# A change to a kernel

A Trainium2 kernel in Tile for eight cores. Each change is traced through the code before it is run; then its result is given, and at the end why.

## The inputs

From the reference program:

~~~python
D_MODEL = 1024
BATCH = 1
SEQ = 256
DEPTH = 2
GRID_W = 64
CTX_LEN = 256
HEAD_DIM = 64
NA_HEADS = 4
WIN_H = 8
WIN_W = 16
GQA_Q_HEADS = 8
GQA_KV_HEADS = 2
GQA_GROUP = GQA_Q_HEADS // GQA_KV_HEADS
MLA_HEADS = 4
MLA_Q_RANK = 256
MLA_KV_RANK = 128
MLA_NOPE_DIM = 64
MLA_ROPE_DIM = 32
MLA_V_DIM = 64
ROPE_THETA = 10000.0
Q_BLOCK = 128
N_BRANCHES = 3
FFN_DIM = 2816
N_EXPERTS = 8
TOP_K = 2
EXPERT_DIM = 2816
EXPERT_ROW_BLOCK = 256
NORM_EPS = 1e-6
N_DENSE = (DEPTH + 1) // 2
N_MOE = DEPTH // 2
NA_WIDTH = NA_HEADS * HEAD_DIM
GQA_WIDTH = GQA_Q_HEADS * HEAD_DIM
MLA_WIDTH = MLA_HEADS * MLA_V_DIM
KV_SIZES = (NA_WIDTH, NA_WIDTH, GQA_KV_HEADS * HEAD_DIM, GQA_KV_HEADS * HEAD_DIM, MLA_KV_RANK, MLA_ROPE_DIM)
Q_SIZES = (NA_WIDTH, GQA_WIDTH, MLA_Q_RANK)
KV_WIDTH = sum(KV_SIZES)
Q_WIDTH = sum(Q_SIZES)
GATE_WIDTH = N_BRANCHES * D_MODEL
IN_WIDTH = KV_WIDTH + Q_WIDTH + GATE_WIDTH
NA_SCALE = HEAD_DIM ** -0.5
GQA_SCALE = HEAD_DIM ** -0.5
~~~

The reference program's inputs, by name, type and shape, before any split over the cores:

~~~text
x: bfloat16 [1, 256, 1024]
c: bfloat16 [1, 1024]
ctx: bfloat16 [1, 256, 1024]
c_ctx: bfloat16 [1024]
w_ada: bfloat16 [2, 1024, 6144]
b_ada: bfloat16 [2, 6144]
norm_mix: bfloat16 [2, 1024]
norm_ffn: bfloat16 [2, 1024]
w_in: bfloat16 [2, 1024, 5024]
q_norm_gqa: bfloat16 [2, 64]
k_norm_gqa: bfloat16 [2, 64]
q_lora_norm: bfloat16 [2, 256]
kv_lora_norm: bfloat16 [2, 128]
w_uq: bfloat16 [2, 256, 384]
w_ukv: bfloat16 [2, 128, 512]
rpb: bfloat16 [2, 4, 15, 31]
w_o_na: bfloat16 [2, 256, 1024]
w_o_gqa: bfloat16 [2, 512, 1024]
w_o_mla: bfloat16 [2, 256, 1024]
w_out: bfloat16 [2, 1024, 1024]
w_ffn_gu: bfloat16 [1, 1024, 5632]
w_ffn_dn: bfloat16 [1, 2816, 1024]
w_router: bfloat16 [1, 1024, 8]
w_moe_gu: bfloat16 [1, 8, 1024, 5632]
w_moe_dn: bfloat16 [1, 8, 2816, 1024]
norm_final: bfloat16 [1024]
~~~

## The kernel

This version passes the check below. Parts that the changes do not touch are left out, as marked.

~~~python
import numpy as np
import concourse.bass as bass
import concourse.tile as tile
from concourse import mybir
F32 = mybir.dt.float32
F16 = mybir.dt.float16
BF = mybir.dt.bfloat16
I32 = mybir.dt.int32
ALU = mybir.AluOpType
ACT = mybir.ActivationFunctionType
AX = mybir.AxisListType
ALL8 = ("core_a", "core_b", "hbm")
GROUPS = [list(range(8))]
EPS = 1e-6
HID = 2816
HC = HID // 8
def input_shard_spec():
    return {
        "x": (None, ALL8, None),
        "ctx": (None, ALL8, None),
        "w_ffn_dn": (None, ALL8, None),
        "w_moe_gu": (None, ALL8, None, None),
        "w_moe_dn": (None, ALL8, None, None),
    }
def _rope_angles(half, pos):
    n_freq = half // 2
    inv = np.power(np.float32(10000.0), -np.arange(n_freq, dtype=np.float32) / np.float32(n_freq)).astype(np.float32)
    rows = (pos // 64).astype(np.float32)
    cols = (pos % 64).astype(np.float32)
    return np.concatenate([rows[:, None] * inv, cols[:, None] * inv], axis=-1).astype(np.float32)
def _tables():
# ... lines 32 to 35 left out
    for c in range(8):
# ... lines 37 to 56 left out
        mask[c] = np.tile(np.where(ok, 0.0, -1e30)[::-1], (4, 1))
# ... lines 58 to 61 left out
def kernel(tc, ins, outs):
    nc = tc.nc
    tab_d = nc.inline_tensor(_tables(), name="core_tab")
    id_d = nc.inline_tensor(np.eye(128, dtype=mybir.dt.np(BF)), name="id_tab")
    bo = np.zeros((128, 128), np.float32)
    bo[:64, :64] = 1.0 / 64
# ... lines 68 to 83 left out
    sp = es.enter_context(tc.sbuf_pool(name="sp", bufs=1))
    pp = es.enter_context(tc.psum_pool(name="pp", bufs=8))
    def ps():
        return pp.tile([128, 512], F32, name="ps", tag="ps")
    wz = cp.tile([128, 512], BF, name="wz")
    nc.vector.memset(wz[:], 0.0)
    def warm(n):
        p = ps()
        for _ in range(n):
            nc.tensor.matmul(p[:], lhsT=wz[:, 0:128], rhs=wz[:], start=True, stop=True)
    onet = cp.tile([128, 1], F32, name="onet")
    nc.vector.memset(onet[:], 1.0)
    epst = cp.tile([128, 1], F32, name="epst")
    nc.vector.memset(epst[:], EPS)
    def log_set():
        tc.keep_in_program_order(nc.scalar.preload_act_table_set("natural_log_exp_and_others"))
    def rsqrt_act(out, ms_psum, tmp):
        nc.scalar.activation(tmp, ms_psum, ACT.Ln, bias=epst[:])
        nc.scalar.activation(out, tmp, ACT.Exp, scale=-0.5)
    pid = nc.sync.partition_id()
    def chunk():
        return wp.tile([128, 4096], BF, name="wc", tag="wc")
    hold = [None]
    def ld(out, src):
        i = nc.sync.dma_start(out, src)
        if hold[0] is not None:
            tc.add_manual_dep(i.ins, hold[0].ins.name, mybir.DependencyInfo(mybir.DependencyClass.Sync, mybir.DependencyReason.DATA), reason="load window")
        return i
    def load_k(src, cols):
        t = chunk()
        v = t[:, 0:8 * cols].rearrange("p (k c) -> p k c", k=8)
        ld(v, src.rearrange("(k p) c -> p k c", p=128))
        return v
    def load_gates(l):
        return load_k(ins["w_in"][l][:, bass.ds(pid * 384 + 1952, 384)], 384)
    def load_wq_misc(l):
        wuq = cp.tile([128, 2, 384], BF, name="wuq", tag="wuq")
        wukv = cp.tile([128, 512], BF, name="wukv", tag="wukv")
        ld(wukv[:], ins["w_ukv"][l])
        ld(wuq[:], ins["w_uq"][l].rearrange("(k p) c -> p k c", p=128))
        return wuq, wukv
    def wq_chunk(l, i):
        return load_k(ins["w_in"][l][:, 512 * i:512 * i + (416 if i == 3 else 512)], 416 if i == 3 else 512)
    def load_wo_only(l):
        wo = []
        for hf in range(2):
            t = chunk()
            v = t[:].rearrange("p (k c) -> p k c", k=8)
            for nm, a0 in (("w_o_na", 0), ("w_o_mla", 2)):
                ld(v[:, a0:a0 + 2, :], ins[nm][l][:, 512 * hf:512 * hf + 512].rearrange("(k p) c -> p k c", p=128))
            for j in range(2):
                ld(v[64 * j:64 * j + 64, 4:8, :], ins["w_o_gqa"][l][256 * j:256 * j + 256, 512 * hf:512 * hf + 512].rearrange("(i p) c -> p i c", p=64))
            wo.append(v)
        return wo
    def load_wout(l):
        return [load_k(ins["w_out"][l][:, 512 * hf:512 * hf + 512], 512) for hf in range(2)]
    def load_wo(l):
        return load_wo_only(l), load_wout(l)
    def load_moe(i):
        tag = {3: "hha", 7: "X2", 8: "X4"}.get(i)
        t = chunk() if tag is None else sp.tile([128, 4096], BF, name="wcx", tag=tag)
# ... lines 145 to 155 left out
    def load_ffn():
        wg = load_k(ins["w_ffn_gu"][0][:, bass.ds(pid * HC, HC)], HC)
        wu = load_k(ins["w_ffn_gu"][0][:, bass.ds(pid * HC + HID, HC)], HC)
        wdt = chunk()
        wd = wdt[:, 0:3072].rearrange("p (j c) -> p j c", j=3)
        ld(wd[:, 0:2, :], ins["w_ffn_dn"][0][0:256, :].rearrange("(j p) c -> p j c", p=128))
        ld(wd[0:96, 2, :], ins["w_ffn_dn"][0][256:352, :])
        return wg, wu, wd
    crow = cp.tile([34, 128], BF, name="crow")
    idb = cp.tile([128, 128], BF, name="idb")
    xin = sp.tile([64, 1024], BF, name="xin", tag="xa")
# ... lines 167 to 175 left out
    rowt = cp.tile([10, 128], BF, name="rowt")
# ... lines 177 to 180 left out
    tab = cp.tile([128, 520], F32, name="tab")
# ... lines 182 to 185 left out
    cst = cp.tile([128, 5, 128], F32, name="cst")
# ... lines 187 to 189 left out
    o1024 = cp.tile([128, 128], F32, name="o1024")
    nc.vector.memset(o1024[:], 1.0 / 1024)
    o256 = cp.tile([128, 128], F32, name="o256")
    nc.gpsimd.memset(o256[:], 1.0 / 256)
    o128 = cp.tile([128, 128], F32, name="o128")
    nc.gpsimd.memset(o128[:], 1.0 / 128)
    warm(6)
    psr = pp.tile([128, 128], BF, name="psr", tag="ps")
    nc.tensor.transpose(psr[:, 0:34], crow[:], idb[0:34, 0:34])
    cpar = cp.tile([128, 34], F32, name="cpar")
    nc.vector.tensor_copy(cpar[:], psr[:, 0:34])
    th = sp.tile([128, 16], F32, name="cth")
    nc.scalar.activation(th[:], cpar[:, 0:16], ACT.Tanh, scale=0.5)
    nc.vector.tensor_scalar(th[:], th[:], 0.5, 0.5, ALU.mult, ALU.add)
    sil = sp.tile([128, 16], F32, name="sil")
    nc.vector.tensor_tensor(sil[:], th[:], cpar[:, 0:16], ALU.mult)
    cv = cp.tile([128, 8, 4], F16, name="cv")
# ... lines 207 to 210 left out
    def ada(w_views, nch, pt, brow, name):
# ... lines 212 to 219 left out
        m0 = sp.tile([128, nch, 4], F32, name=f"m0{name}")
        nc.vector.tensor_copy(m0[:], pv)
        m1 = cp.tile([128, nch, 2], F32, name=f"m1{name}")
        nc.vector.tensor_tensor(m1[:], m0[:, :, 0:2], m0[:, :, 2:4], ALU.add)
        nc.vector.tensor_tensor(m1[:], m1[:], pt[:, brow:brow + nch].unsqueeze(2).to_broadcast([128, nch, 2]), ALU.add)
        allm = cp.tile([128, 8, nch * 2], F32, name=f"all{name}")
# ... lines 226 to 231 left out
    def rms_stats(NT):
        sq = sp.tile([128, 8, 64], F32, name="sq", tag="sq")
        p = ps()
        sk = sp.tile([128, 2, 64], F32, name="sk", tag="sk")
        for h in range(2):
            nc.scalar.activation(sq[:, 4 * h:4 * h + 4, 0:NT], xT[:, 4 * h:4 * h + 4, 0:NT], ACT.Square)
            nc.vector.tensor_reduce(sk[:, h, 0:NT], sq[:, 4 * h:4 * h + 4, 0:NT].rearrange("p k t -> p t k"), axis=AX.X, op=ALU.add)
            nc.tensor.matmul(p[:, 0:NT], lhsT=o1024[:], rhs=sk[:, h, 0:NT], start=(h == 0), stop=(h == 1))
        rstd = sp.tile([128, 64], F32, name="rstd", tag="rstd")
        rsqrt_act(rstd[:, 0:NT], p[:, 0:NT], rstd[:, 0:NT])
        return rstd
    def rms_mod(A, B, NT, rstd=None, low=True):
        G = NT // 32
        xa = sp.tile([128, 8, 64], F32, name="xa", tag="xa")
        t = sp.tile([128, 8, 64], F32, name="h32", tag="h32")
        hh = sp.tile([128, 8, 64], F16, name="hh", tag="hh")
        hl = sp.tile([128, 8, 64], F16, name="hl", tag="hl") if low else None
        def gv(z, h0):
            return z[:, h0:h0 + 4, 0:NT].rearrange("p k (g t) -> p k g t", g=G)
        def bc(m, h0):
            return m[:, h0:h0 + 4, 0:G].unsqueeze(3).to_broadcast([128, 4, G, 32])
# ... lines 253 to 270 left out
    xT = cp.tile([128, 8, 64], F32, name="xT")
    psx = pp.tile([128, 8, 64], BF, name="psx", tag="ps")
# ... lines 273 to 276 left out
    psr2 = pp.tile([128, 128], BF, name="psr2", tag="ps")
    nc.tensor.transpose(psr2[:, 0:10], rowt[:], idb[0:10, 0:10])
    par = cp.tile([128, 10], F32, name="par")
# ... lines 280 to 286 left out
    rowt2 = cp.tile([34, 128], BF, name="rowt2")
    idf = cp.tile([128, 128], F32, name="idf")
    nc.gpsimd.tensor_copy(idf[:], idb[:])
    idh = cp.tile([128, 128], F16, name="idh")
    nc.gpsimd.tensor_copy(idh[:], idb[:])
    rvb = cp.tile([128, 128], BF, name="rvb")
    nc.gpsimd.tensor_copy(rvb[:], cst[:, 4, :])
    rpbt, biasb = [], []
    def load_rpb(l):
        t = cp.tile([128, 4, 64], BF, name=f"rpb{l}")
        for h in range(4):
            off0 = l * 1860 + h * 465 + 7 * 31 + 15 - 31
            src = bass.AP(ins["rpb"][:].tensor if hasattr(ins["rpb"][:], "tensor") else ins["rpb"],
                          off0 - (pid // 2) * 31 - (pid % 2) * 32, [[1, 32], [31, 4], [1, 64]])
            ld(t[32 * h:32 * h + 32], src)
        rpbt.append(t)
    def make_bias(l):
        b = cp.tile([128, 256], BF, name=f"biasb{l}")
        nc.gpsimd.tensor_tensor(
            b[:].rearrange("p (t r c) -> p t r c", t=2, r=8),
            rpbt[l][:].rearrange("p a (r t c) -> p t (a r) c", r=2, t=2),
            maskt.rearrange("p (t r c) -> p t r c", t=2, r=8), ALU.add)
        biasb.append(b)
    par2 = cp.tile([128, 34], F32, name="par2")
    def load_par2():
        ld(rowt2[0:16, :], ins["norm_ffn"].rearrange("l (k p) -> (l k) p", p=128))
        ld(rowt2[16:24, :], ins["norm_final"].rearrange("(k p) -> k p", p=128))
        ld(rowt2[24:28, :], ins["b_ada"][0, bass.ds(pid * 512 + 2048, 512)].rearrange("(k p) -> k p", p=128))
        ld(rowt2[28:34, :], ins["b_ada"][1, bass.ds(pid * 768, 768)].rearrange("(k p) -> k p", p=128))
    def make_par2():
        psr3 = pp.tile([128, 128], BF, name="psr3", tag="ps")
        nc.tensor.transpose(psr3[:, 0:34], rowt2[:], idb[0:34, 0:34])
        nc.vector.tensor_copy(par2[:], psr3[:, 0:34])
    def make_A(gains, sc, name):
        a = cp.tile([128, 8, 2], F32, name=name)
        nc.vector.scalar_tensor_tensor(a[:], sc, 1.0, gains.unsqueeze(2).to_broadcast([128, 8, 2]), ALU.add, ALU.mult)
        return a[:]
    ropes = []
    for l in range(2):
        Cg = cp.tile([128, 2, 64], F32, name=f"Cg{l}")
        Sg = cp.tile([128, 2, 64], F32, name=f"Sg{l}")
        sw = ps()
        nc.tensor.matmul(sw[:, 0:2], lhsT=permg, rhs=par[:, 6 + l:10 + l - 1 + (1 - l):2], start=True, stop=True)
        gsw = sp.tile([128, 2], F32, name="gsw", tag="gsw")
        nc.vector.tensor_copy(gsw[:], sw[:, 0:2])
# ... lines 332 to 335 left out
        if l == 0:
            rmq = cp.tile([96, 2, 64], F32, name="rmq")
            nc.vector.tensor_scalar(rmq[:], rm, float(96 ** -0.5), None, ALU.mult)
        ropes.append((Cg, Sg))
    warm(14)
    NS = 256
    iot = cp.tile([128, NS], F32, name="iot")
    nc.gpsimd.iota(iot[:], pattern=[[1, NS]], base=0, channel_multiplier=0, allow_small_or_imprecise_dtypes=True)
    oneb = cp.tile([128, 128], BF, name="oneb")
    nc.gpsimd.memset(oneb[:], 1.0)
    upb = cp.tile([128, 128], BF, name="upb")
    nc.gpsimd.tensor_copy(upb[:], upper)
    mods = {}
    for l in range(2):
        NT = 64 if l == 0 else 32
        NG = NT // 32
        NV = 2 if l == 0 else 1
# ... lines 353 to 356 left out
        def wcol(k, c0, n):
            t, o = c0 // 512, c0 % 512
            assert o + n <= 512
            return wq[t][:, k, o:o + n]
        Cg, Sg = ropes[l]
        _, hh, hl = rms_mod(A1, B1, 64, rstd0 if l == 0 else None)
        GD = F32
        hha = sp.tile([128, 8, 8, NT], F16, name="hha", tag="hha")
# ... lines 365 to 376 left out
        def proj(out, col_fn, NTk):
            for v, hx in enumerate((hh, hl)):
                for k in range(8):
                    nc.tensor.matmul(out, lhsT=col_fn(k), rhs=hx[:, k, 0:NTk], start=(v == 0 and k == 0), stop=(v == 1 and k == 7))
        cs = sp.tile([128, 3, 64], F32, name="cs", tag="cs")
        csq = sp.tile([128, 3, 64], F32, name="csq", tag="csq")
        crs = sp.tile([128, 128], F32, name="crs", tag="crs")
        cn = sp.tile([128, 3, 64], F32, name="cn", tag="cn")
        chi = sp.tile([128, 3, 64], F16, name="chi", tag="chi")
        clo = sp.tile([128, 3, 64], F16, name="clo", tag="clo")
        krs = sp.tile([96, 64], F32, name="krs", tag="krs")
        def latent(psc_v, a0, a1, n, ones, gcol, rcol):
            nc.scalar.copy(cs[:, a0:a1, 0:n], psc_v)
            nc.scalar.activation(csq[:, a0:a1, 0:n], psc_v, ACT.Square)
            pss = ps()
            for i in range(a0, a1):
                nc.tensor.matmul(pss[:, 0:n], lhsT=ones[:], rhs=csq[:, i, 0:n], start=(i == a0), stop=(i == a1 - 1))
            cr = crs[:, rcol:rcol + n]
            rsqrt_act(cr, pss[:, 0:n], cr)
            for d in (chi, cn):
                for i in range(a0, a1):
                    nc.vector.scalar_tensor_tensor(d[:, i, 0:n], cs[:, i, 0:n], par[:, gcol + i - a0:gcol + i - a0 + 1], cr, ALU.mult, ALU.mult)
            nc.vector.tensor_tensor(clo[:, a0:a1, 0:n], cn[:, a0:a1, 0:n], chi[:, a0:a1, 0:n], ALU.subtract)
# ... lines 400 to 403 left out
        gs = sp.tile([128, 5, 64], F32, name="gs", tag="gs")
        gsq = sp.tile([128, 5, 64], F32, name="gsq", tag="gsq")
        grs = sp.tile([128, 5, 64], F32, name="grs", tag="grs")
        ga = sp.tile([128, 5, 64], F32, name="ga", tag="ga")
        gb = sp.tile([128, 5, 64], F32, name="gb", tag="gb")
        G = sp.tile([128, 2, 4, 32], F32, name="G", tag="G")
        KG = sp.tile([128, 64], F32, name="KG", tag="KG")
        def gnorm(src, a0, a1, n, ti):
# ... lines 412 to 415 left out
            p1v = p1[:, 0:w * n].rearrange("p (a t) -> p a t", a=w)
            nc.tensor.matmul(p1v, lhsT=bones, rhs=gsq[:, a0:a1, 0:n], start=True, stop=True)
            p2 = ps()
            p2v = p2[:, 0:w * n].rearrange("p (a t) -> p a t", a=w)
            nc.tensor.matmul(p2v, lhsT=permg, rhs=gs[:, a0:a1, 0:n], start=True, stop=True)
            rsqrt_act(grs[:, a0:a1, 0:n], p1v, grs[:, a0:a1, 0:n])
            nc.vector.tensor_tensor(ga[:, a0:a1, 0:n], gs[:, a0:a1, 0:n], Cg[:, ti, 0:n].unsqueeze(1).to_broadcast([128, w, n]), ALU.mult)
# ... lines 423 to 432 left out
        QN = sp.tile([64, 4, 64], F32, name="QN", tag="QN")
        KN = sp.tile([64, 4, 64], F32, name="KN", tag="KN")
# ... lines 435 to 439 left out
        pskr = ps()
        nc.tensor.matmul(pskr[64:96, 0:64], lhsT=permm[64:96, 64:96], rhs=krs[64:96, :], start=True, stop=True)
        kr1 = sp.tile([96, 64], F32, name="kr1", tag="kr1")
        nc.vector.tensor_tensor(kr1[64:96, :], krs[64:96, :], rm[64:96, 0, :], ALU.mult)
        kr2 = sp.tile([96, 64], F32, name="kr2", tag="kr2")
        nc.vector.tensor_tensor(kr2[64:96, :], pskr[64:96, 0:64], rm[64:96, 1, :], ALU.mult)
        vsb = sp.tile([64, NV, 640], F16, name="vsb", tag="vsb")
# ... lines 447 to 452 left out
        def vstore(src, c0, c1):
            nc.scalar.copy(vsb[:, 0, c0:c1], src)
            if NV == 2:
                nc.vector.tensor_tensor(vsb[:, 1, c0:c1], src, vsb[:, 0, c0:c1], ALU.subtract)
        vstore(psv[0:64, 0:384], 0, 384)
        wgt = wgate_next
        gf = sp.tile([128, 8, 3, NT], GD, name="gf", tag="X3")
        def gate_tile(b):
            pg_ = ps()
            pgv = pg_[:, 0:8 * NT].rearrange("p (r t) -> p r t", r=8)
            for k in range(8):
                nc.tensor.matmul(pgv, lhsT=wgt[:, k, 128 * b:128 * b + 128], rhs=hha[:, :, k, :], start=(k == 0), stop=(k == 7))
            nc.vector.tensor_scalar(gf[:, :, b, :], pgv, -80.0, None, ALU.max)
        def gates_finish():
# ... lines 467 to 474 left out
            gate = sp.tile([128, 8, 3, NT], GD, name="gate", tag="gate")
# ... lines 476 to 484 left out
        for h in range(4):
            nc.tensor.matmul(psm[0:64, 64 * h:64 * h + 64], lhsT=wukv[:, 128 * h:128 * h + 64], rhs=chi[:, 0, :], start=True, stop=False)
            nc.tensor.matmul(psm[0:64, 64 * h:64 * h + 64], lhsT=wukv[:, 128 * h:128 * h + 64], rhs=clo[:, 0, :], start=False, stop=True)
        psvm = ps()
        wv = wukv[:].rearrange("p (h c) -> p h c", h=4)[:, :, 64:128]
        nc.tensor.matmul(psvm[0:64, 0:256], lhsT=chi[:, 0, :], rhs=wv, start=True, stop=False)
        mup_last = nc.tensor.matmul(psvm[0:64, 0:256], lhsT=clo[:, 0, :], rhs=wv, start=False, stop=True)
        vstore(psvm[0:64, 0:256], 384, 640)
        KM = sp.tile([96, 4, 64], F32, name="KM", tag="KM")
        nc.scalar.copy(KM[0:64], psm[0:64, 0:256].rearrange("p (h t) -> p h t", h=4))
        nc.vector.tensor_tensor(KM[64:96], kr1[64:96, :].unsqueeze(1).to_broadcast([32, 4, 64]), kr2[64:96, :].unsqueeze(1).to_broadcast([32, 4, 64]), ALU.add)
        KGa = sp.tile([128, 8, 64], F32, name="KGa", tag="KGa")
        KNa = sp.tile([64, 8, 256], F32, name="KNa", tag="X2")
        KMa = sp.tile([96, 8, 256], F32, name="KMa", tag="X1")
        Va = sp.tile([128, 4, NV, 640], F16, name="Va", tag="X4")
# ... lines 500 to 566 left out
        qms = sp.tile([96, 4, 64], F32, name="qms", tag="qms")
        nc.scalar.copy(qms[:, :, 0:NT], psqv)
        psq2 = ps()
        psq2v = psq2[0:96, 0:4 * NT].rearrange("p (h t) -> p h t", h=4)
        nc.tensor.matmul(psq2v, lhsT=permm[0:96, 0:96], rhs=qms[:, :, 0:NT], start=True, stop=True)
        QM = sp.tile([96, 4, 64], F32, name="QM", tag="QM")
        qm2 = sp.tile([96, 4, 64], F32, name="qm2", tag="qm2")
# ... lines 574 to 582 left out
        y = sp.tile([128, 8, 64], F16, name="y", tag="qm2")
        yl = sp.tile([128, 8, 64], F16, name="yl", tag="KN")
        ys2 = [y, yl][0:NV]
        py = [ps() for _ in range(NG)]
        def scores(g, grp):
# ... lines 588 to 591 left out
            S = ps()
            if grp[0] == "G":
                j = int(grp[1])
                kv = KGa[:].rearrange("d r (t p) -> d t r p", p=16)[64 * j:64 * j + 64, t0:4]
                nc.tensor.matmul(S[:, 0:nk], lhsT=G[64 * j:64 * j + 64, g].rearrange("p a t -> p (a t)"), rhs=kv, start=True, stop=True)
            else:
                Q, Ka, rws = (QN, KNa, 64) if grp == "N" else (QM, KMa, 96)
                nb = grp == "N" and g == 0
                for h in range(4):
                    kv = Ka[:].rearrange("d r (h t p) -> d h t r p", h=4, p=16)[0:rws, h, t0:4]
                    nc.tensor.matmul(S[32 * h:32 * h + 32, 0:nk], lhsT=Q[0:rws, h, q0:q0 + 32], rhs=kv, start=True, stop=not nb, skip_group_check=nb)
                if nb:
                    nc.tensor.matmul(S[:, 0:256], lhsT=rvb[:], rhs=biasb[l][:], start=False, stop=True, skip_group_check=True)
            nmx = sp.tile([128, 1], F32, name="nmx", tag="nmx", bufs=4)
            nc.vector.tensor_reduce(nmx[:], S[:, 0:nk], axis=AX.X, op=ALU.max, negate=True)
            P = sp.tile([128, 512], F16, name="P", tag="PP", bufs=4)
            rs = sp.tile([128, 1], F32, name="rs", tag="rs", bufs=4)
            nc.scalar.activation(P[:, 0:nk], S[:, 0:nk], ACT.Exp, bias=nmx[:], accum_out=rs[:])
            ri = sp.tile([128, 1], F32, name="ri", tag="ri", bufs=4)
            nc.vector.reciprocal(ri[:], rs[:])
            dg = sp.tile([128, 2, 128], F16, name="dg", tag="dg", bufs=4)
# ... lines 613 to 616 left out
        def transposed(it, n):
            g, grp, nt, P, dg = it
            pt = ps()
            for t in range(nt):
                for v in range(NV):
                    nc.tensor.matmul(pt[:, 128 * t:128 * t + 128], lhsT=P[:, 128 * t:128 * t + 128], rhs=dg[:, v, :], start=(v == 0), stop=(v == NV - 1))
            PT = sp.tile([128, 4, 128], F16, name="PT", tag="PT", bufs=3)
            nc.scalar.copy(PT[:, 0:nt, :], pt[:, 0:128 * nt].rearrange("p (t r) -> p t r", t=nt))
            return g, grp, nt, PT
# ... lines 626 to 638 left out
        def gather_y(b):
            for g in range(NG):
                q0 = 32 * g
                if b == 1:
                    views = [(slice(0, 128), slice(4, 8), py[g][:, 0:128].rearrange("p (a q) -> p a q", a=4))]
                else:
                    o, k0 = (128, 0) if b == 0 else (256, 2)
                    views = [(slice(64 * hp, 64 * hp + 64), slice(k0, k0 + 2), py[g][64 * hp:64 * hp + 64, o:o + 128].rearrange("p (a h q) -> p a h q", a=2, h=2)[:, :, hp, :]) for hp in range(2)]
                for r, kk, src in views:
                    nc.scalar.copy(y[r, kk, q0:q0 + 32], src)
                    if NV == 2:
                        nc.vector.tensor_tensor(yl[r, kk, q0:q0 + 32], src, y[r, kk, q0:q0 + 32], ALU.subtract)
        mb = {}
        mh = sp.tile([128, 8, 64], F16, name="mh", tag="qms")
        ml = sp.tile([128, 8, 64], F16, name="ml", tag="hl")
        mhl = [mh, ml][0:NV]
        def out_proj(b):
            a0, a1 = ((0, 2), (4, 8), (2, 4))[b]
            po = ps()
            pov = po[:].rearrange("p (f t) -> p f t", f=8)
            for f in range(8):
                for kk in range(a0, a1):
                    for yi, yy in enumerate(ys2):
                        nc.tensor.matmul(pov[:, f, 0:NT], lhsT=wo[f // 4][:, kk, 128 * (f % 4):128 * (f % 4) + 128], rhs=yy[:, kk, 0:NT], start=(kk == a0 and yi == 0), stop=(kk == a1 - 1 and yi == NV - 1))
            m = sp.tile([128, 8, 64], F32, name="mb", tag=("sq", "xa", "rt")[b])
            for h0 in (0, 4):
                fs = slice(h0, h0 + 4)
                nc.vector.tensor_tensor(m[:, fs, 0:NT], gate[:].rearrange("p r i t -> p (r i) t")[:, 8 * b + h0:8 * b + h0 + 4, :], pov[:, fs, 0:NT], ALU.mult)
                if b == 2:
                    nc.gpsimd.tensor_tensor(m[:, fs, 0:NT], m[:, fs, 0:NT], mb[1][:, fs, 0:NT], ALU.add)
                if b == 0:
                    nc.vector.tensor_tensor(mh[:, fs, 0:NT], m[:, fs, 0:NT], mb[2][:, fs, 0:NT], ALU.add)
                    if NV == 2:
                        pass
            if b == 0 and NV == 2:
                for h0 in (0, 4):
                        fs = slice(h0, h0 + 4)
                        nc.vector.tensor_tensor(m[:, fs, 0:NT], m[:, fs, 0:NT], mb[2][:, fs, 0:NT], ALU.add)
                        nc.vector.tensor_tensor(ml[:, fs, 0:NT], m[:, fs, 0:NT], mh[:, fs, 0:NT], ALU.subtract)
            mb[b] = m
        items = [(g, grp) for grps in (("G0", "G1"), ("M",), ("N",)) for g in range(NG) for grp in grps]
        done = {}
        for b, grps in ((1, ("G0", "G1")), (2, ("M",)), (0, ("N",))):
            done[max(i for i, it in enumerate(items) if it[1] in grps)] = b
        sc_q, pt_q, todo = [], [], []
        for n in range(len(items) + 3):
            if n < len(items):
                sc_q.append(scores(*items[n]))
            if l == 0 and n == 2:
                make_par2()
                mods[0] = ada([(wada_b, 512)], 4, par2, 24, "b")
                hold[0] = trig[0]
                wout = load_wout(0)
                wffn = load_ffn()
                w1a = load_k(ins["w_ada"][1][:, bass.ds(pid * 768, 512)], 512)
                w1b = load_k(ins["w_ada"][1][:, bass.ds(pid * 768 + 512, 256)], 256)
                wq_n = [wq_chunk(1, i) for i in (1, 0)]
            if 2 <= n <= len(items) + 1:
                pt_q.append(transposed(sc_q[n - 2], n))
            if todo:
                out_proj(todo.pop())
            if n >= 3:
                values(pt_q[n - 3])
                if n - 3 in done:
                    gather_y(done[n - 3])
                    todo.append(done[n - 3])
        if l == 1:
            wmoe += [load_moe(i) for i in (7, 8)]
        log_set()
        warm(3)
        out_proj(todo.pop())
        pw = ps()
        pwv = pw[:].rearrange("p (f t) -> p f t", f=8)
        nc.tensor.matmul(pw[:], lhsT=wz[:, 0:128], rhs=wz[:], start=True, stop=True)
        for mi, mm in enumerate(mhl):
            for f in range(8):
                for kk in range(8):
                    nc.tensor.matmul(pwv[:, f, 0:NT], lhsT=wout[f // 4][:, kk, 128 * (f % 4):128 * (f % 4) + 128], rhs=mm[:, kk, 0:NT], start=False, stop=(kk == 7 and mi == NV - 1), skip_group_check=True)
        if l == 0:
            g1, sh2, sc2, g2 = (mods[0][:, 8 * i:8 * i + 8, :] for i in range(4))
        else:
            g1, sh2, sc2, g2 = (mods[1][:, 16 + 8 * i:24 + 8 * i, :] for i in range(4))
        def resid(pv, gt, f0, f1):
            n = f1 - f0
            t = sp.tile([128, 4, 64], F32, name="rt", tag="rt2", bufs=2)
            tv = t[:, 0:n, 0:NT].rearrange("p k (g t) -> p k g t", g=NG)
            nc.vector.tensor_tensor(tv, pv.rearrange("p k (g t) -> p k g t", g=NG), gt[:, f0:f1, 0:NG].unsqueeze(3).to_broadcast([128, n, NG, 32]), ALU.mult)
            nc.vector.tensor_tensor(xT[:, f0:f1, 0:NT], xT[:, f0:f1, 0:NT], t[:, 0:n, 0:NT], ALU.add)
        for h0 in (0, 4):
            resid(pwv[:, h0:h0 + 4, 0:NT], g1, h0, h0 + 4)
        A2 = make_A(par2[:, 8 * l:8 + 8 * l], sc2, f"A2{l}")
        h2, h2hi, _ = rms_mod(A2, sh2, NT, low=False)
        if l == 0:
            h2h = h2hi[:].rearrange("p k t -> p (k t)")
            h2a = sp.tile([128, 8, 512], F16, name="h2a", tag="X2")
            with tc.collective(replica_groups=GROUPS, shared_outs=[h2a[:]], sems=1) as cc:
                (r,) = cc.sems
                cc.remote_dma_broadcast_einops(h2a[:], h2h, remote_sem=r, repeat="R p f -> S p R f")
                cc.wait_inc(r, 16, acquire=[h2a[:]])
                hold[0] = cc.last_trigger
            wg, wu, wd = wffn
            wq = [wq_n[1], wq_n[0], None, wq_chunk(1, 3)]
            wq[2] = wq_chunk(1, 2)
            wuq, wukv = load_wq_misc(1)
            wgate_next = load_gates(1)
            wo_next = load_wo_only(1)
            mods[1] = ada([(w1a, 512), (w1b, 256)], 6, par2, 28, "c")
            warm(14)
            acts = sp.tile([128, 3, 512], F16, name="acts", tag="X3")
            hv = h2a[:].rearrange("p r (k t) -> p k r t", k=8)
            for jt in range(3):
                n = 128 if jt < 2 else 96
                pgt, put = ps(), ps()
                for k in range(8):
                    nc.tensor.matmul(pgt[0:n, :], lhsT=wg[:, k, 128 * jt:128 * jt + n], rhs=hv[:, k], start=(k == 0), stop=(k == 7))
                for k in range(8):
                    nc.tensor.matmul(put[0:n, :], lhsT=wu[:, k, 128 * jt:128 * jt + n], rhs=hv[:, k], start=(k == 0), stop=(k == 7))
                tht = sp.tile([128, 512], F32, name="tht", tag=("xa", "h32")[jt % 2])
                nc.scalar.activation(tht[0:n, :], pgt[0:n, :], ACT.Silu)
                nc.vector.tensor_tensor(acts[0:n, jt, :], put[0:n, :], tht[0:n, :], ALU.mult)
            fo2 = sp.tile([128, 2, 8, 256], F16, name="fo2", tag="hha")
            fr2 = sp.tile([128, 2, 8, 256], F16, name="fr2", tag="X4")
            for hf in range(2):
                fo, fr = fo2[:, hf], fr2[:, hf]
                pds = [ps() for _ in range(4)]
                for jts in ((0, 1), (2,)):
                    for f in range(4):
                        for jt in jts:
                            n = 128 if jt < 2 else 96
                            nc.tensor.matmul(pds[f][:], lhsT=wd[0:n, jt, 512 * hf + 128 * f:512 * hf + 128 * f + 128], rhs=acts[0:n, jt, :], start=(jt == 0), stop=(jt == 2))
                for f in range(4):
                    eng = nc.scalar.copy if f % 2 == 0 else nc.vector.tensor_copy
                    eng(fo[:, :, 64 * f:64 * f + 64], pds[f][:].rearrange("p (r t) -> p r t", r=8))
                with tc.collective(replica_groups=GROUPS, shared_outs=[fr], sems=1) as cc:
                    (r,) = cc.sems
                    cc.remote_dma_broadcast_einops(fr, fo, remote_sem=r, rearrange="R p S f -> S p R f")
                    cc.wait_inc(r, 16, acquire=[fr])
                    ltrig = cc.last_trigger
            for hf in range(2):
                if hf == 1:
                    warm(6)
                pr = ps()
                for R in range(8):
                    nc.tensor.matmul(pr[:, 0:256], lhsT=idh[:], rhs=fr2[:, hf, R, :], start=(R == 0), stop=(R == 7))
                resid(pr[:, 0:256].rearrange("p (k t) -> p k t", k=4), g2, 4 * hf, 4 * hf + 4)
            log_set()
            hold[0] = ltrig
            wout_next = load_wout(1)
        else:
            h2h = h2hi
            ph = pp.tile([32, 1024], F16, name="ph", tag="ps")
            for k in range(8):
                nc.tensor.transpose(ph[:, 128 * k:128 * k + 128], h2h[:, k, 0:32], idh[:])
            h2t = sp.tile([32, 1024], F16, name="h2t", tag="rt")
            nc.vector.tensor_copy(h2t[:], ph[:])
            wrb = sp.tile([128, 8, 8], BF, name="wrb")
            nc.scalar.dma_start(wrb[:], ins["w_router"][0].rearrange("(k p) e -> p k e", p=128))
            wr = sp.tile([128, 8, 8], F32, name="wr")
            nc.vector.tensor_copy(wr[:], wrb[:])
            nc.vector.tensor_tensor(h2[:, :, 0:32], h2[:, :, 0:32], sh2[:, :, 0:1].to_broadcast([128, 8, 32]), ALU.add)
            plg = ps()
            for k in range(8):
                nc.tensor.matmul(plg[0:32, 0:8], lhsT=h2[:, k, 0:32], rhs=wr[:, k, :], start=(k == 0), stop=(k == 7))
            lg = plg[0:32, 0:8]
            m8 = sp.tile([32, 8], F32, name="m8")
            nc.vector.max(m8[:], lg)
            nm1 = sp.tile([32, 1], F32, name="nm1")
            nc.vector.tensor_scalar(nm1[:], m8[:, 0:1], -1.0, None, ALU.mult)
            ex = sp.tile([32, 8], F32, name="ex")
            nc.scalar.activation(ex[:], lg, ACT.Exp, bias=nm1[:])
            den = sp.tile([32, 1], F32, name="den")
            nc.vector.scalar_tensor_tensor(ex[:], lg, m8[:, 1:2], ex[:], ALU.is_ge, ALU.mult, accum_out=den[:])
            nc.vector.reciprocal(den[:], den[:])
            wt = sp.tile([32, 8], F32, name="wt")
            nc.vector.tensor_scalar(wt[:], ex[:], den[:], None, ALU.mult)
            h2ta = sp.tile([128, 2, 1024], F16, name="h2ta", tag="gate")
            wta = sp.tile([128, 2, 8], F32, name="wta")
            with tc.collective(replica_groups=GROUPS, shared_outs=[h2ta[:], wta[:]], sems=2) as cc:
                s0, s1 = cc.sems
                cc.remote_dma_broadcast_einops(h2ta[:], h2t[:], remote_sem=s1, repeat="R (t p) f -> S (R p) t f", sizes=dict(t=2, p=16))
                cc.remote_dma_broadcast_einops(wta[:], wt[:], remote_sem=s0, repeat="R (t p) f -> S (R p) t f", sizes=dict(t=2, p=16))
                cc.wait_inc(s0, 16, acquire=[wta[:]])
                cc.wait_inc(s1, 16, acquire=[h2ta[:]])
                hold[0] = cc.last_trigger
            wmoe += [load_moe(i) for i in range(9, 17)]
            warm(6)
            we8 = sp.tile([128, 2, 8], F32, name="we8")
            nc.vector.tensor_tensor(we8[:], wta[:], eone.unsqueeze(1).to_broadcast([128, 2, 8]), ALU.mult)
            we = sp.tile([128, 2], F32, name="we")
            nc.vector.reduce_sum(we[:], we8[:], axis=AX.X)
            msk = sp.tile([128, 2], F32, name="msk")
            mskb = sp.tile([128, 2], BF, name="mskb")
            nc.vector.tensor_scalar(mskb[:], we[:], 0.0, None, ALU.is_gt)
            nc.vector.tensor_scalar(msk[:], we[:], 0.0, None, ALU.is_gt)
            ppos = ps()
            nc.tensor.matmul(ppos[:, 0:1], lhsT=upb[:], rhs=mskb[:, 0:1], start=True, stop=True)
            nc.tensor.matmul(ppos[:, 1:2], lhsT=upb[:], rhs=mskb[:, 1:2], start=True, stop=False)
            nc.tensor.matmul(ppos[:, 1:2], lhsT=oneb[:], rhs=mskb[:, 0:1], start=False, stop=True)
            pos = sp.tile([128, 2], F32, name="pos")
            nc.vector.tensor_copy(pos[:], ppos[:, 0:2])
            sel = sp.tile([128, 2, NS], F16, name="sel")
            selw = sp.tile([128, 2, NS], F16, name="selw")
            for t in range(2):
                nc.vector.tensor_scalar(sel[:, t, :], iot[:], pos[:, t:t + 1], msk[:, t:t + 1], ALU.is_equal, ALU.mult)
            pcnt = ps()
            nc.tensor.matmul(pcnt[:, 0:2], lhsT=oneb[:], rhs=mskb[:], start=True, stop=True)
            cnt2 = sp.tile([128, 2], F32, name="cnt2")
            nc.vector.tensor_copy(cnt2[:], pcnt[:, 0:2])
            cnt = sp.tile([128, 2], F32, name="cnt")
            nc.vector.tensor_tensor(cnt[:, 0:1], cnt2[:, 0:1], cnt2[:, 1:2], ALU.add)
            cnti = sp.tile([128, 2], I32, name="cnti")
            nc.vector.tensor_scalar(cnti[:, 0:1], cnt[:, 0:1], 1.0, None, ALU.max)
            warm(5)
            tc.keep_in_program_order(nc.scalar.preload_act_table_set("silu_and_others"))
            xs = sp.tile([128, 8, NS], BF, name="xs", tag="X3")
            for k2 in range(4):
                px = ps()
                for kk in range(2):
                    k = 2 * k2 + kk
                    for t in range(2):
                        nc.tensor.matmul(px[:, NS * kk:NS * kk + NS], lhsT=h2ta[:, t, 128 * k:128 * k + 128], rhs=sel[:, t, :], start=(t == 0), stop=(t == 1))
                eng = nc.scalar.copy if k2 % 2 == 0 else nc.vector.tensor_copy
                eng(xs[:, 2 * k2:2 * k2 + 2, :], px[:].rearrange("p (k n) -> p k n", k=2))
            rn = nc.tensor.value_load(cnti[0:1, 0:1], min_val=1, max_val=256)
            shn = nc.tensor.shape_register(0)
            nc.tensor.move_shape([shn], [[(1, rn)]])
            act = sp.tile([128, 22, NS], BF, name="act", tag="X1")
            pgu = [ps() for _ in range(4)]
            for t in pgu:
                nc.tensor.matmul(t[:], lhsT=wz[:, 0:128], rhs=wz[:], start=True, stop=True)
            for j2 in range(11):
                wc, wcu = wmoe[j2]
                pgt, put = pgu[2 * (j2 % 2)], pgu[2 * (j2 % 2) + 1]
                for jj in range(2):
                    for w, dst in ((wc, pgt), (wcu, put)):
                        for k in range(8):
                            nc.tensor.matmul(dst[:, NS * jj:NS * jj + NS].shape_from_register(shn), lhsT=w[:, k, 128 * jj:128 * jj + 128], rhs=xs[:, k, :].shape_from_register(shn), start=(k == 0), stop=(k == 7))
                tht = sp.tile([128, 512], F32, name="tht", tag=("xa", "h32")[j2 % 2])
                nc.scalar.activation(tht[:], pgt[:], ACT.Silu)
                nc.vector.tensor_tensor(act[:, 2 * j2:2 * j2 + 2, :].rearrange("p a n -> p (a n)"), put[:], tht[:], ALU.mult)
            for t in range(2):
                nc.vector.tensor_scalar(selw[:, t, :], iot[:], pos[:, t:t + 1], we[:, t:t + 1], ALU.is_equal, ALU.mult)
            swT = sp.tile([128, 2, 256], F16, name="swT")
            pst = pp.tile([128, 2, 256], F16, name="pst", tag="ps")
            for sc in range(2):
                for t in range(2):
                    nc.tensor.transpose(pst[:, sc, 128 * t:128 * t + 128], selw[:, t, 128 * sc:128 * sc + 128], idh[:])
            nc.vector.tensor_copy(swT[:], pst[:])
            ys = sp.tile([128, 2, 1024], F16, name="ys", tag="gate")
            pyT = [ps() for _ in range(4)]
            for t in pyT:
                nc.tensor.matmul(t[:], lhsT=wz[:, 0:128], rhs=wz[:], start=True, stop=True)
            for j in range(22):
                v, jj = wmoe[11 + j // 4], j % 4
                for f in range(8):
                    nc.tensor.matmul(pyT[f // 2][:, NS * (f % 2):NS * (f % 2) + NS].shape_from_register(shn), lhsT=v[:, jj, 128 * f:128 * f + 128], rhs=act[:, j, :].shape_from_register(shn), start=False, stop=(j == 21), skip_group_check=True)
            ysT = sp.tile([128, 8, NS], F16, name="ysT", tag="hha")
            for f2 in range(4):
                eng = nc.scalar.copy if f2 % 2 == 0 else nc.vector.tensor_copy
                eng(ysT[:, 2 * f2:2 * f2 + 2, :], pyT[f2][:].rearrange("p (f n) -> p f n", f=2))
            for sc in range(2):
                pt2 = pp.tile([128, 1024], F16, name="pt2", tag="ps")
                for f in range(8):
                    nc.tensor.transpose(pt2[:, 128 * f:128 * f + 128], ysT[:, f, 128 * sc:128 * sc + 128], idh[:])
                for hf, eng in enumerate((nc.scalar.copy, nc.vector.tensor_copy)):
                    eng(ys[:, sc, 512 * hf:512 * hf + 512], pt2[:, 512 * hf:512 * hf + 512])
            warm(2)
            mo2 = sp.tile([128, 2, 8, 128], F16, name="mo2", tag="X3")
            mr2 = sp.tile([128, 2, 8, 128], F16, name="mr2", tag="X4")
            def combine(hf):
                for f4 in range(4):
                    f = 4 * hf + f4
                    pd = ps()
                    for sc in range(2):
                        nc.tensor.matmul(pd[:, 0:256], lhsT=ys[:, sc, 128 * f:128 * f + 128], rhs=swT[:, sc, :], start=(sc == 0), stop=(sc == 1))
                    eng = nc.scalar.copy if f % 2 == 0 else nc.vector.tensor_copy
                    eng(mo2[:, hf, :, 32 * f4:32 * f4 + 32].rearrange("p r (t q) -> p t r q", t=2), pd[:, 0:256].rearrange("p (t r q) -> p t r q", t=2, r=8))
            for hf in range(2):
                combine(hf)
            log_set()
            with tc.collective(replica_groups=GROUPS, shared_outs=[mr2[:, 0], mr2[:, 1]], sems=2) as cc:
                for hf in range(2):
                    cc.remote_dma_broadcast_einops(mr2[:, hf], mo2[:, hf], remote_sem=cc.sems[hf], rearrange="R p S f -> S p R f")
                for hf in range(2):
                    cc.wait_inc(cc.sems[hf], 16, acquire=[mr2[:, hf]])
    warm(10)
    gf32 = sp.tile([128, 8, 32], F32, name="gf32", tag="h32")
    sq = sp.tile([128, 8, 64], F32, name="sq", tag="sq")
    sk = sp.tile([128, 2, 64], F32, name="sk", tag="sk")
    pms = ps()
    pts = []
    prs = [ps(), ps()]
    for hf in range(2):
        for R in range(8):
            nc.tensor.matmul(prs[hf][:, 0:128], lhsT=idh[:], rhs=mr2[:, hf, R, :], start=(R == 0), stop=(R == 7))
    for hf in range(2):
        h0, hs4 = 4 * hf, slice(4 * hf, 4 * hf + 4)
        pr = prs[hf]
        resid(pr[:, 0:128].rearrange("p (k t) -> p k t", k=4), g2, h0, h0 + 4)
        nc.scalar.activation(sq[:, hs4, 0:32], xT[:, hs4, 0:32], ACT.Square)
        nc.vector.tensor_tensor(gf32[:, hs4, :], xT[:, hs4, 0:32], par2[:, 16 + h0:20 + h0].unsqueeze(2).to_broadcast([128, 4, 32]), ALU.mult)
        nc.vector.tensor_reduce(sk[:, hf, 0:32], sq[:, hs4, 0:32].rearrange("p k t -> p t k"), axis=AX.X, op=ALU.add)
        po = ps()
        for k in range(4):
            nc.tensor.transpose(po[0:32, 128 * k:128 * k + 128], gf32[:, h0 + k, :], idf[:])
        nc.tensor.matmul(pms[0:32, 0:1], lhsT=sk[:, hf, 0:32], rhs=o1024[:, 0:1], start=(hf == 0), stop=(hf == 1))
        pts.append(po)
    rstd = sp.tile([32, 1], F32, name="rstdf")
    nc.scalar.activation(rstd[:], pms[0:32, 0:1], ACT.Ln, bias=epst[0:32])
    nc.scalar.activation(rstd[:], rstd[:], ACT.Exp, scale=-0.5)
    ob = sp.tile([32, 1024], BF, name="ob", tag="rt")
    nc.scalar.mul(ob[:, 0:512], pts[0][0:32, :], rstd[:])
    nc.vector.tensor_scalar(ob[:, 512:1024], pts[1][0:32, :], rstd[:], None, ALU.mult)
    oa = sp.tile([128, 2, 1024], BF, name="oa", tag="X2")
    with tc.collective(replica_groups=GROUPS, shared_outs=[oa[:]], sems=1) as cc:
        (r,) = cc.sems
        cc.remote_dma_broadcast_einops(oa[:], ob[:], remote_sem=r, repeat="R (t p) f -> S (R p) t f", sizes=dict(t=2, p=16))
        cc.wait_inc(r, 16, acquire=[oa[:]])
    ov = outs[0][0].rearrange("(r t p) d -> t r p d", t=2, p=16)
    for t in range(2):
        eng = nc.sync if t == 0 else nc.scalar
        eng.dma_start(ov[t], oa[:, t, :])
    es.close()
~~~

## The check

Each version is built for the chip and then run in the instruction-level simulator with its race detector on. The run must end, and the outputs must be finite and agree with the reference within bounds. A version can fail by a data race, a semaphore race, a deadlock, NaN or inf, wrong values, a read of memory that it has not written, or a refusal by the build. The simulator fills memory that was never written with NaN and refuses most reads of bytes that still belong to an earlier tile. Tile gives a tile its slot at its first write; tiles of one tag take their slots in the order in which the code first writes them, while other ready work may be reordered; a deadlock over slots is found when the kernel is built.

## Change 1, to the kernel above

~~~diff
--- before.py
+++ after.py
@@ -836,7 +836,7 @@
             nc.tensor.matmul(ppos[:, 1:2], lhsT=oneb[:], rhs=mskb[:, 0:1], start=False, stop=True)
             pos = sp.tile([128, 2], F32, name="pos")
             nc.vector.tensor_copy(pos[:], ppos[:, 0:2])
-            sel = sp.tile([128, 2, NS], F16, name="sel")
+            sel = sp.tile([128, 2, NS], BF, name="sel")
             selw = sp.tile([128, 2, NS], F16, name="selw")
             for t in range(2):
                 nc.vector.tensor_scalar(sel[:, t, :], iot[:], pos[:, t:t + 1], msk[:, t:t + 1], ALU.is_equal, ALU.mult)
@@ -848,20 +848,22 @@
             nc.vector.tensor_tensor(cnt[:, 0:1], cnt2[:, 0:1], cnt2[:, 1:2], ALU.add)
             cnti = sp.tile([128, 2], I32, name="cnti")
             nc.vector.tensor_scalar(cnti[:, 0:1], cnt[:, 0:1], 1.0, None, ALU.max)
-            warm(5)
+            pxs = [ps() for _ in range(4)]
+            for t in pxs:
+                nc.tensor.matmul(t[:], lhsT=wz[:, 0:128], rhs=wz[:], start=True, stop=True)
             tc.keep_in_program_order(nc.scalar.preload_act_table_set("silu_and_others"))
+            rn = nc.tensor.value_load(cnti[0:1, 0:1], min_val=1, max_val=256)
+            shn = nc.tensor.shape_register(0)
+            nc.tensor.move_shape([shn], [[(1, rn)]])
             xs = sp.tile([128, 8, NS], BF, name="xs", tag="X3")
             for k2 in range(4):
-                px = ps()
+                px = pxs[k2]
                 for kk in range(2):
                     k = 2 * k2 + kk
                     for t in range(2):
-                        nc.tensor.matmul(px[:, NS * kk:NS * kk + NS], lhsT=h2ta[:, t, 128 * k:128 * k + 128], rhs=sel[:, t, :], start=(t == 0), stop=(t == 1))
+                        nc.tensor.matmul(px[:, NS * kk:NS * kk + NS].shape_from_register(shn), lhsT=h2ta[:, t, 128 * k:128 * k + 128], rhs=sel[:, t, :].shape_from_register(shn), start=False, stop=(t == 1), skip_group_check=True)
                 eng = nc.scalar.copy if k2 % 2 == 0 else nc.vector.tensor_copy
                 eng(xs[:, 2 * k2:2 * k2 + 2, :], px[:].rearrange("p (k n) -> p k n", k=2))
-            rn = nc.tensor.value_load(cnti[0:1, 0:1], min_val=1, max_val=256)
-            shn = nc.tensor.shape_register(0)
-            nc.tensor.move_shape([shn], [[(1, rn)]])
             act = sp.tile([128, 22, NS], BF, name="act", tag="X1")
             pgu = [ps() for _ in range(4)]
             for t in pgu:
~~~

### Trace

1. The hunks, in order.
 - Hunk 1: `sel` changes from F16 to BF, still `[128, 2, NS]` and untagged in `sp`; `selw` stays F16.
 - Hunk 2a: `warm(5)` (one `ps` tile, no reader) goes; four `ps` tiles `pxs` are created, each filled by a `wz` matmul over 512 columns.
 - Hunk 2b: `value_load`, `shape_register(0)` and `move_shape` move from after the `xs` loop to before it.
 - Hunk 2c: `px = ps()` becomes `pxs[k2]`; the gather matmuls take `shn` on output and moving operand, with `start=False` and `skip_group_check=True`.

2. Does BF harm `sel`? Its writer is `tensor_scalar(sel[:, t, :], iot[:], pos..., msk..., ALU.is_equal, ALU.mult)`, computed in fp32, and it gives 0 or 1. Both are exact in BF. Size per partition is 2*256*2 = 1024 bytes, as before. The printed readers of `sel` are the gather matmuls only; the fp16 transposes against `idh` read `selw`, which is unchanged.

3. Is an F16 stationary operand with a BF moving operand refused? The gather has `lhsT=h2ta` (F16) and `rhs=sel` (BF). The latent value product has the same pairing: `lhsT=chi[:, 0, :]` in F16 with `rhs=wv` from `wukv` in BF. A one-hot BF column selects the F16 value exactly into fp32 PSUM. This pairing is accepted by a printed line that already builds.

4. Who defines each accumulator before `start=False`? For k2=0, `nc.tensor.matmul(t[:], lhsT=wz[:, 0:128], rhs=wz[:], start=True, stop=True)` writes zeros into all 128 partitions and 512 fp32 columns, one 2 KiB bank. The Trainium skill's PSUM page says a first matmul clears the bank's bits and sets them where it writes, and a later one without the flag adds where set. So kk=0, t=0 adds to zero in columns 0..rn-1; t=1 adds to that; kk=1 does the same from column 256. No later `start=True` touches that bank to clear the first half. At k2=3 the halves are k=6 and k=7, in `pxs[3]`.

5. Does the full-width evacuation read unwritten columns? `px[:]` reads 512 columns. With rn=60, columns 60..255 and 316..511 are written only by the zero matmul, so they read as 0. In the old form those columns came from all-zero `sel` columns, hence also 0. Every byte of `xs` is finite.

6. Can a routed token fall beyond rn? `cnt` sums both `oneb` counts, and `cnti` is max(cnt, 1). `upper` is filled in an omitted part of the tables, so its strictness is not visible here. The later gate/up and down matmuls already stop at the same rn columns, and `selw` picks rows by the same `pos` and `iot`; a token at index rn would already lose its expert result in the passing version. With rn=1 and no routed token, `sel` is zero and column 0 stays zero. The truncation removes only zero columns.

7. Is the register set before its new first use? `cnti[:, 0:1]` is written from `cnt`, then read at `[0:1, 0:1]` by `value_load`; the producing chain mskb, pcnt, cnt2, cnt, cnti does not need `xs` or `pxs`. `move_shape([shn], [[(1, rn)]])` follows and the gathers follow it on the same engine. Each gather names `shn`, which names its producer. No printed line rewrites `shn` later.

8. Is the register form legal on these operands? The output view is a [128,256] fp32 PSUM slice, as for `dst[:, NS * jj:NS * jj + NS].shape_from_register(shn)`; the moving view is a two-byte slice of a 3-D tile, as for `xs[:, k, :]`. The shape is one dimension of unit step, so both sides take rn elements. The `pyT` lines carry the same `start=False` form over zeroed banks.

9. Do slots close a cycle? Order of tag `ps`: ph, plg, warm, ppos, pcnt, pxs0..3, pgu0..3. With eight slots, pxs0..2 wait for tiles before ph, pxs3 for ph (copied to `h2t`). pgu0..3 wait for plg, warm, ppos, pcnt, all with finished consumers that precede the gathers. The next tile, `pst`, needs pxs0, released by the copy to `xs`. No wait points forward.

10. Are waits lost with `warm(5)`? It wrote a private tile nobody read. Copies on Scalar and Vector work on different `pxs` banks, and a bank's gathers precede its copy through the tile dependency. The table preload stays before the copies on Scalar.

11. Forecast: the riskiest new access is the full `px[:]` read after register-shortened matmuls, closed by the 512-column zero matmul. The remaining doubt is the builder's tracking of the register by the moved gathers. No fault follows from the printed lines, so a pass is expected.

Verdict before the run: it passes the check (chance of passing: 88 in 100).

### Result

The version passed the check.

## Why change 1 passed

A near version read memory that it had not written, or went out of bounds:

~~~text
concourse.bass_interp.WorkerFailure: Worker process crashed during simulation: 1 (exit code 1), 3 (exit code 1), 4 (exit code 1), 5 (exit code 1), 6 (exit code 1), 7 (exit code 1), 8 (exit code 1)
Worker 1 raised RuntimeError: Attempt to read data for psum tensor ps_2720 (id: 119) accessed memory that's potentially conflicting with
- ps_2510 (line 87, id: 111)
(The other workers' errors are in this exception's `raised`, and on stderr.)
~~~

From that version to this one:

~~~diff
--- before.py
+++ after.py
@@ -849,5 +849,7 @@
             cnti = sp.tile([128, 2], I32, name="cnti")
             nc.vector.tensor_scalar(cnti[:, 0:1], cnt[:, 0:1], 1.0, None, ALU.max)
-            warm(5)
+            pxs = [ps() for _ in range(4)]
+            for t in pxs:
+                nc.tensor.matmul(t[:], lhsT=wz[:, 0:128], rhs=wz[:], start=True, stop=True)
             tc.keep_in_program_order(nc.scalar.preload_act_table_set("silu_and_others"))
             rn = nc.tensor.value_load(cnti[0:1, 0:1], min_val=1, max_val=256)
@@ -856,9 +858,9 @@
             xs = sp.tile([128, 8, NS], BF, name="xs", tag="X3")
             for k2 in range(4):
-                px = ps()
+                px = pxs[k2]
                 for kk in range(2):
                     k = 2 * k2 + kk
                     for t in range(2):
-                        nc.tensor.matmul(px[:, NS * kk:NS * kk + NS].shape_from_register(shn), lhsT=h2ta[:, t, 128 * k:128 * k + 128], rhs=sel[:, t, :].shape_from_register(shn), start=(t == 0), stop=(t == 1))
+                        nc.tensor.matmul(px[:, NS * kk:NS * kk + NS].shape_from_register(shn), lhsT=h2ta[:, t, 128 * k:128 * k + 128], rhs=sel[:, t, :].shape_from_register(shn), start=False, stop=(t == 1), skip_group_check=True)
                 eng = nc.scalar.copy if k2 % 2 == 0 else nc.vector.tensor_copy
                 eng(xs[:, 2 * k2:2 * k2 + 2, :], px[:].rearrange("p (k n) -> p k n", k=2))
~~~

The weakest place is the evacuation: `eng(xs[:, 2 * k2:2 * k2 + 2, :], px[:]...)` reads all 512 columns of a bank, while each gather with `shape_from_register(shn)` writes only rn columns from 0 or from 256. The other columns must have been written under this tile's name. `nc.tensor.matmul(t[:], lhsT=wz[:, 0:128], rhs=wz[:], start=True, stop=True)` writes them as zeros over each `pxs` bank and sets its bits, so the `start=False` gathers add to zero and the tail of `xs` is 0.

The near version had the shortened gathers with `px = ps()` and no zero matmul. Its message says a read of `ps_2720` met bytes of `ps_2510`; the lines that differ touch only one kind of PSUM tile that is read, `px`, and its one reader is the `px[:]` copy; ids 119 and 111 are 8 apart, which fits `bufs=8`. `start=(t == 0)` clears bits, not data (the Trainium skill's PSUM page), so it could not fill those columns.

The deciding rule, that most reads of bytes still belonging to an earlier tile are refused, comes from the check and the message. In the passing kernel before the change, each gather wrote its whole 256 columns, so both halves were written. That kernel already uses the zeroed-bank form with `start=False` for `pyT`.

On a chip. No chip run of this version is shown, and a pass in the simulator leaves that open.

The trace in hindsight. The forecast was right. Step 5 decided it, resting on step 4: 512 columns read, 512 zeroed first. One phrase of step 9 is false: the `warm(6)` tile has no consumer, so its slot waits only for its own matmuls, and the conclusion stands. Step 9's slot count recounts correctly: with `ph` first, `pxs[3]` is the ninth tile and takes the slot of `ph`; `pgu` takes those of `plg`, the `warm(6)` tile, `ppos` and `pcnt`; `pst` takes that of `pxs[0]`. Step 6 could not see how `upper` is filled and used the later rn-column matmuls instead. The result settles, in the simulator, the doubt in step 11 about register tracking by the moved gathers.

To carry over. When a matmul's width becomes a register value but the copy out of PSUM keeps its full width, find the write that covers the remaining columns under the same tile, and check that it sets the bits on which a `start=False` matmul then adds.
